# A change to a kernel

A Trainium2 kernel in raw Bass. Each change is traced through the code before it is run; then its result is given, and at the end why.

## The inputs

From the reference program:

~~~python
D_MODEL = 1024
BATCH = 1
SEQ = 256
DEPTH = 1
HEAD_DIM = 64
RWKV_HEADS = 6
RWKV_W = RWKV_HEADS * HEAD_DIM
D_DECAY_LORA = 64
D_AAA_LORA = 64
D_GATE_LORA = 128
RWKV_SPLITS = (RWKV_W, RWKV_W, RWKV_W, D_DECAY_LORA, D_AAA_LORA, D_GATE_LORA)
RWKV_COLS = sum(RWKV_SPLITS)
GN_EPS = 64e-5
NSA_Q_HEADS = 6
NSA_KV_GROUPS = 2
NSA_Q_PER_KV = NSA_Q_HEADS // NSA_KV_GROUPS
NSA_W = NSA_Q_HEADS * HEAD_DIM
NSA_KV_W = NSA_KV_GROUPS * HEAD_DIM
NSA_N_BRANCH = 3
NSA_SPLITS = (NSA_W,) + (NSA_KV_W,) * 6 + (NSA_Q_HEADS * NSA_N_BRANCH,)
NSA_COLS = sum(NSA_SPLITS)
CMP_LEN = 32
CMP_STRIDE = 16
CMP_HIDDEN = 128
SEL_LEN = 64
SEL_TOPK = 16
WINDOW = 512
Q_BLOCK = 64
FORCED_BONUS = 1e3
NEG_INF = -1e30
S5_GROUPS = 16
S5_CH = 16
S5_W = S5_GROUPS * S5_CH
S5_STATE = 64
DT_MIN = 0.001
DT_MAX = 0.1
D_MIX = RWKV_W + NSA_W + S5_W
N_IN = RWKV_COLS + NSA_COLS + S5_W
D_FF = 2816
CONV_W = 3
PLE_DIM = 256
NORM_EPS = 1e-6
DEPTH_2 = 2
N_POOL_LAYERS = DEPTH_2 // 2
ATTN_BLOCK = 128
def setup_inputs(seed=0):
    out = dict(first_inputs(seed))
    for name, value in second_inputs(seed + 1).items():
        if name != "x":
            out[name + "_2"] = value
    return out
def setup_inputs(seed=0):
    import zlib
    import numpy as np
    out = dict(_drawn_inputs(seed))
    spreads = {}
    factors = {'post_mix_norm': 3.738,
     'pre_ffn_norm': 3.498,
     'post_ffn_norm': 4.765,
     'rw_k_k': 7.73,
     'rw_k_a': 4.228,
     'rw_gn_w': 4.828,
     'rw_gn_b': 4.522,
     'cmp_pe_k': 64.0,
     'cmp_pe_v': 8.0,
     's5_lam_re': 64.0,
     's5_lam_im': 25.6,
     's5_log_dt': 26.544,
     's5_b_re': 36.896,
     's5_b_im': 35.752,
     's5_c_re': 36.808,
     's5_c_im': 36.28,
     'conv_b': 3.578,
     'ple_norm': 8.0,
     'ada_b_2': 3.27,
     'norm1_g_2': 7.089,
     'norm2_g_2': 4.892,
     'pool_scale_2': 3.654,
     'kv_norm_g_2': 8.0,
     'kv_ada_b_2': 8.0,
     'ffn_conv_b_2': 8.0}
    for name, (base, spread) in spreads.items():
        noise = np.random.default_rng([zlib.crc32(name.encode()), seed]).standard_normal(out[name].shape)
        drawn = base * np.exp(spread * noise) if base else spread * noise
        out[name] = __import__('jax').numpy.asarray(drawn.astype(out[name].dtype))
    for name, factor in factors.items():
        out[name] = (out[name] * factor).astype(out[name].dtype)
    return out
~~~

## The kernel

This version passes the check below. Parts that the changes do not touch are left out, as marked.

~~~python
import itertools
import math
from contextlib import ExitStack
import concourse.bass as bass
from concourse import mybir
F32 = mybir.dt.float32
F32R = mybir.dt.float32r
ALU = mybir.AluOpType
ACT = mybir.ActivationFunctionType
AX = mybir.AxisListType
P = 128
T = 256
D = 1024
KT = D // P
FF = 2816
FT = FF // P
# ... lines 17 to 50 left out
    def settle(self):
        for signal, value in self.open.values():
            self.eng.wait_ge(signal, value)
        self.open = {}
def two_block_kernel(nc, a, out):
    ctx = ExitStack()
    with ctx:
# ... lines 58 to 119 left out
            flat = arena[:, off:off + n]
            return flat if len(dims) == 1 else shaped(flat, *dims)
        def parts(name, off, *dims):
            assert off + math.prod(dims) <= ARENA
            return place(name, ARENA0 + off, F32R, *dims)
        banks = ctx.enter_context(nc.psum_tensor("banks", [P, BANKS, 512], F32))
        xtok = at(0, 2, D)
        stage = at(2048, 6, P)
        ptok = at(2816, 2, T)
        zs = at(0, RW_TILES, T)
        kcs = at(2816, 4, T)
        kd = at(3840, 4, T)
        qT = at(4864, 3, T)
        vtok = at(5632, 2, T)
        gate = at(6144, 2, 18)
        uT = at(6208, 2, T)
        lora_w = at(6720, 384)
        g2_w = at(7104, 384)
        cw2 = at(7488, 3, HD)
        M0 = 7680
        tabC, tabS = at(M0, 8, T), at(M0 + 2048, 8, T)
        BT = at(M0 + 4096, 2, 2, P)
        CT = at(M0 + 4608, 2, 2, P)
        wglu = at(M0 + 5120, 2, 512)
        s5w = at(M0 + 6144, 2, 5, 2, T)
        s5v = at(M0 + 11264, 24, 8)
        bfull = at(M0 + 11456, 2, 8, 16)
        bmul = at(M0 + 11712, 2, 8, 16)
        bdup = at(M0 + 11968, 2, 8, 2, 16)
        cdup = at(M0 + 12480, 2, 2, P)
        ygel = at(M0 + 12992, 2, T)
        s5g = at(M0 + 13504, 2, T)
        powr = at(M0 + 14016, 2, 8)
        ptmp = at(M0 + 14032, 2, 8, P)
        assert M0 + 16080 <= ARENA
        nsc = at(M0 + 17664, 2, 2, T)
        gate_rows = ygel[0:18, 0, :]
        npt = at(M0 + 18688, 2, 4, P)
        NB = M0 + 15312
        otok = at(M0 + 14480, 2, 384)
        chid = at(NB, P)
        hid = at(NB + 768, 2, 32)
        kcT = at(NB + 896, 2, NCMP)
        vbd = at(NB + 928, 2, 3, HD)
        csc = at(NB + 1312, 2, 6, 32)
        cst = at(NB + 1696, 2, 4, 6)
        nst = at(NB + 1744, 4, 4, 2)
        cpt = (at(M0 + 14032, 2, P), at(NB + P, 2, P))
        hidv = at(M0 + 14288, 2, 3, 32)
        W = [at(M0 + 768 * i, 3, T) for i in range(12)]
        TM = [[at(M0 + 768 * i, 2, 3, P) for i in range(6)] + [at(M0 + 15360 + 768 * i, 2, 3, P) for i in range(3)],
              [at(o, 2, 3, P) for o in (2816, 3584, 4352, 5664, 6432, M0 + 17664, M0 + 18432)] +
              [place("hn_a", HN, F32, 2, 3, P), place("hn_b", HN + KT * T, F32, 2, 3, P)]]
        KEEP = [[at(M0 + 12288 + 768 * i, 2, 3, P) for i in range(4)],
                [TM[0][4], TM[0][5], TM[1][7], at(768, 2, 3, P)]]
        tok4 = [at(M0 + 9216, 4, 3, P), at(5664, 4, 3, P)]
        AM = [at(M0 + 10752, 3, 2, P), place("am_1", HN + KT * T, F32, 3, 2, P)]
        AU = [at(M0 + 11520, 3, 2, P), at(1536, 3, 2, P)]
        EB, HB = at(M0, 4, 3, P), at(M0 + 1536, 4, 3, P)
        ST = at(2816, 7, 3, P)
        Pend = at(5632, 3, 8)
        assert M0 + 17664 <= ARENA
# ... lines 182 to 188 stand in the diff
        assert 13312 + FT * T <= HI0
        ct = at(5632, 2, 2, T)
        eT = at(8192, KT, T)
        eb, sqb, yb = at(6656, KT, T), at(8704, KT, T), at(10752, KT, T)
        pu = at(10240, KT, T)
        pv = at(12288, 2, D)
        dk, dv, dq = at(0, 2, 6, T), at(3072, 2, 2, 3, T), at(6144, 2, 6, T)
        late_sums = at(0, 512)
        dsc = [shaped(late[:, 6 * T:9 * T], 2, 3 * P), at(9216, 2, 6 * P)]
        dpt = [(at(18808, 3, P), shaped(late[:, 9 * T:9 * T + 3 * P], 3, P)), (at(10752, 6, P), at(11520, 6, P))]
        attn = at(12288, KT, T)
        dst = at(14336, 4, 3, 2)
        hn2 = at(14400, KT, T)
        hn2_lo, hn2_hi = parts("hn2_lo", 14400, KT, T), parts("hn2_hi", 16448, KT, T)
        assert 18496 + 39 * KT <= 18808 and 18808 + 3 * P <= HI0
        late_pad = at(18496, KT, 39)
        outt = at(0, 2, D)
        dint = at(12288, 2, T)
        wide_sb = at(12800, T)
        def rows(x, pat, **k):
            return x.rearrange(pat, **k)
        vecs = [("pre_mix", rows(a["pre_mix_norm"], "l (j p) -> (l j) p", p=P)),
                ("post_mix", rows(a["post_mix_norm"], "l (j p) -> (l j) p", p=P)),
                ("pre_ffn", rows(a["pre_ffn_norm"], "l (j p) -> (l j) p", p=P)),
                ("post_ffn", rows(a["post_ffn_norm"], "l (j p) -> (l j) p", p=P)),
                ("ple_norm", rows(a["ple_norm"], "l (j p) -> (l j) p", p=P)),
                ("norm1", rows(a["norm1_g_2"], "l (j p) -> (l j) p", p=P)),
                ("norm2", rows(a["norm2_g_2"], "l (j p) -> (l j) p", p=P)),
                ("kv_norm", rows(a["kv_norm_g_2"], "(j p) -> j p", p=P)),
                ("final", rows(a["final_g_2"], "(j p) -> j p", p=P)),
                ("c", rows(a["c_2"], "l (j p) -> (l j) p", p=P)),
                ("pool_scale", rows(a["pool_scale_2"], "l (j p) -> (l j) p", p=P)),
                ("mu", rows(a["shift_mu"], "l (j p) -> (l j) p", p=P)),
                ("w0", rows(a["rw_w0"], "l (j p) -> (l j) p", p=P)),
                ("a0", rows(a["rw_a0"], "l (j p) -> (l j) p", p=P)),
                ("k_k", rows(a["rw_k_k"], "l (j p) -> (l j) p", p=P)),
                ("k_a", rows(a["rw_k_a"], "l (j p) -> (l j) p", p=P)),
                ("r_k", rows(a["rw_r_k"], "l (j p) -> (l j) p", p=P)),
                ("gn_w", rows(a["rw_gn_w"], "l (j p) -> (l j) p", p=P)),
                ("gn_b", rows(a["rw_gn_b"], "l (j p) -> (l j) p", p=P)),
                ("pe_k", rows(a["cmp_pe_k"], "l (j q) d -> (l j) (q d)", q=2)),
                ("pe_v", rows(a["cmp_pe_v"], "l (j q) d -> (l j) (q d)", q=2)),
                ("s5_d", rows(a["s5_d"], "l (j p) -> (l j) p", p=P)),
                ("lam_re", rows(a["s5_lam_re"], "l (j g) n -> (l j) (g n)", g=2)),
                ("lam_im", rows(a["s5_lam_im"], "l (j g) n -> (l j) (g n)", g=2)),
                ("ada_b", rows(a["ada_b_2"], "l (j p) -> (l j) p", p=P)),
                ("kv_ada_b", rows(a["kv_ada_b_2"], "(j p) -> j p", p=P)),
                ("conv_w", rows(a["conv_w"], "l w (j p) -> (l w j) p", p=P)),
                ("conv_b", rows(a["conv_b"], "l (j p) -> (l j) p", p=P)),
                ("fconv_w", rows(a["ffn_conv_w_2"], "l w (j p) -> (l w j) p", p=P)),
                ("fconv_b", rows(a["ffn_conv_b_2"], "l (j p) -> (l j) p", p=P))]
        row0, n = {}, 0
        for name, src in vecs:
            row0[name] = n
            n += src.shape[0]
        assert n <= 6 * P
        row0["log_dt"] = 6 * P
        def col(name, i=0):
            return par[:, row0[name] + i:row0[name] + i + 1]
        def cols(name, n, i=0):
            return par[:, row0[name] + i:row0[name] + i + n]
        omm, hw0, ha0, omka = (lambda i: drv[:, i:i + 1]), (lambda i: drv[:, 11 + i:12 + i]), \
            (lambda i: drv[:, 14 + i:15 + i]), (lambda i: drv[:, 17 + i:18 + i])
        eps_col, gn_eps_col = drv[:, 20:21], drv[:, 22:23]
        def mc(layer, which, i):
            j = 48 * layer + 8 * which + i
            return mod[:, j:j + 1]
# ... lines 256 to 292 left out
        for f in range(3):
# ... lines 294 to 297 left out
            for m in range(4):
                for i in range(3):
                    chunk_src["down", f, m, i] = k256(ffn_down[f], m, 8 * i, min(8 * i + 8, FT))
# ... lines 301 to 333 left out
        def given_back(job):
# ... lines 335 to 346 left out
            if job[0] == "uu" and job[1] > 0:
                return sem("act_split"), FT * job[1] + job[2] + 1
# ... lines 349 to 372 left out
        conv_base = [0, 2 * FT, 3 * FT]
# ... lines 374 to 384 left out
        def _(pe):
# ... lines 386 to 407 left out
                return bank
            def opened(job):
                bank = next_bank()
                numbered(job, bank)
                return banks[:, bank, :]
            def held_back():
                bank = next_bank()
                held.add(bank)
                return bank
            def gathered(i):
                numbered(("acc", i), held_back())
            begun = set()
            def in_turn(key):
                if key not in chunk_no:
                    slot = len(chunk_no) % SLOTS
                    chunk_no[key] = len(chunk_no)
                    landed_count[slot] += 16 * len(chunk_src[key])
                    chunk_landed[key] = (landed[slot], landed_count[slot])
                    if key in split:
                        split_no[key] = len(split_no)
            def chunk(key):
                if key not in begun:
                    in_turn(key)
                    begun.add(key)
                    if key == early[0]:
                        pe.wait_ge(sem("early_hi"), 1)
                    elif key in early:
                        pe.wait_ge(sem("early_lo"), early.index(key))
                    elif key in split:
                        pe.wait_ge(sem("lo_ready"), split_no[key] + 1)
                    else:
                        pe.wait_ge(*chunk_landed[key])
                used_at[key] = job_no[current[0]]
                chunk_used[key] = (psum_ready, used_at[key] + 1)
                if key in split or key in early:
                    k, n = KT if key in early else chunk_src[key][0].shape[1], 0
                    n = chunk_flat(key)[0].shape[1] // k
                    return [shaped(part, k, n) for part in chunk_flat(key)[1:]]
                return chunk_view(key)
            def copied(job):
                pe.wait_ge(*freed(job))
            def mm(o, l, r, start=True, stop=True, **k):
                return nc.tensor.matmul(o, l, r, start=start, stop=stop, **k)
            def close(ins, jobs=1):
                ins.then_inc(psum_ready, jobs)
            def turn(job, pieces):
                b, off = opened(job), 0
                for src in pieces:
                    n, m = src.shape[0], src.shape[1]
                    last = nc.tensor.transpose(b[0:m, off:off + n], src, ident[0:n, 0:n])
                    off += n
                close(last)
            def tile(job, key, c0, rhs, part=0, kts=KT, m=P, first=None, n=T):
                b = opened(job)
                w = chunk(key)[part]
                for k in range(kts):
                    if first:
                        first(k)
                    l = w[:, k, c0:c0 + m]
                    last = mm(b[0:m, 0:n], l, rhs[:, k, :], start=(k == 0), stop=(k == kts - 1))
                close(last)
            def three_passes(o, w, x, start, stop):
                (w_lo, w_hi), (x_lo, x_hi) = w, x
# ... lines 471 to 476 stand in the diff
                for k in range(KT):
                    last = three_passes(b[0:m, 0:T], [v[:, k, c0:c0 + m] for v in w], [v[:, k, :] for v in x],
                                        k == 0, k == KT - 1)
                close(last)
            def split_rows(job, outs, key, x):
                b = opened(job)
                w = chunk(key)
                for cols_, cut in outs:
                    for k in range(KT):
                        last = three_passes(b[:, cols_], [v[:, k, cut] for v in x], [v[:, k, :] for v in w],
                                            k == 0, k == KT - 1)
                close(last)
            def steadied(o, n):
                for _ in range(n):
                    mm(o[:, 0:T], steady[:, :], steady[:, :].unsqueeze(1).broadcast_to([P, 2, P]))
            def first_tiles(rnd, jobs, x, ks=tuple(range(KT)), ms=None, norm=None, idle=0):
                low, high = x
                todo = []
                if norm is not None:
                    b_ms = opened(("ms", norm[0]))
                for job, key, c0 in jobs:
                    b = opened(job)[:, 0:T]
                    todo.append((b, [v[:, :, c0:c0 + P] for v in chunk(key)]))
                steadied(todo[0][0], idle)
                for n, k in enumerate(ks):
                    pe.wait_ge(sem("x_high"), KT * (rnd + 1) + n + 1)
                    for b, (w_lo, w_hi) in todo:
                        mm(b, w_hi[:, k, :], high[:, k, :], start=(n == 0), stop=False)
                        mm(b, w_lo[:, k, :], high[:, k, :], start=False, stop=False)
                for t, (b, (_, w_hi)) in enumerate(todo):
                    for n, k in enumerate(ks):
                        if t == 0:
                            pe.wait_ge(sem("x_split"), KT * (rnd + 1) + n + 1)
                        if t == 0 and n == KT - 1 and norm is not None:
                            mean_square_of(norm[0], b_ms, norm[1], (0,))
                        if t == len(todo) - 1 and n == KT - 1 and ms is not None:
                            gathered(ms)
                        last = mm(b, w_hi[:, k, :], low[:, k, :], start=False, stop=(n == KT - 1))
                    close(last, 2 if ms is not None and t == len(todo) - 1 else 1)
            def mean_square_of(i, b, sq, ks):
                for k in ks:
                    if i == 2:
                        pe.wait_ge(sem("squares_summed"), 1)
                    elif i in SUMMED and k == 0:
                        copied(("acc", i))
                    elif i in SUMMED:
                        pe.wait_ge(sem("squares"), square_base[i] + k + 1)
                    elif k % 2 == 0 or k == KT - 1:
                        pe.wait_ge(sem("squares"), square_base[i] + (1, 1, 2, 2, 3, 3, 4, 5)[k])
                    for s in range(2):
                        last = mm(b[:, s:s + 1], sq[:, k, s * P:s * P + P], ones_mean[:, 0:1],
                                  start=(k == s == 0), stop=(k == KT - 1 or i == 2), skip_group_check=True)
                if ks[-1] == KT - 1 or i == 2:
                    close(last)
                    if i in SUMMED:
                        held.remove(bank_no["acc", i])
            def spread(i, scratch=True):
                for x in range(3 if scratch else 0):
                    opened(("xs", i, x))
                b = opened(("wd", i))
                if i in (3, 5, 6, 7, 8):
                    steadied(b, 5)
                pe.wait_ge(sem("rs_small"), NORM_ORDER.index(i) + 1)
# ... lines 540 to 551 left out
            def last_tile(job, key, x, ms):
# ... lines 553 to 557 left out
                for k in range(KT):
                    last = three_passes(b[:, 0:T], [v[:, k, 128:256] for v in w], [v[:, k, :] for v in x],
# ... lines 560 to 569 left out
            def ada(n=1):
                for _ in range(n):
                    if ada_left:
# ... lines 573 to 582 left out
                        for k in range(KT):
# ... lines 584 to 588 left out
                            last = mm(banks[q:q + 32, ADA_BANK, :], x, w[:, k % 4, :],
                                      start=(first and k < 4), stop=(final and k >= 4), tile_position=(0, q),
                                      skip_group_check=True)
# ... lines 592 to 620 left out
            for k in range(KT):
                pe.wait_ge(sem("x_high"), k + 1)
                for b, (_, w_hi) in todo:
                    mm(b, w_hi[:, k, :], hn_hi[:, k, :], start=(k == 0), stop=False)
            for k in range(KT):
                pe.wait_ge(sem("x_split"), k + 1)
                for b, (_, w_hi) in todo:
                    mm(b, w_hi[:, k, :], hn_lo[:, k, :], start=False, stop=False)
            pe.wait_ge(sem("first_lo"), 1)
            for b, (w_lo, _) in todo:
                for k in range(KT):
                    last = mm(b, w_lo[:, k, :], hn_hi[:, k, :], start=False, stop=(k == KT - 1))
# ... lines 633 to 703 left out
            def compressed_scores():
# ... lines 705 to 707 left out
                for s in range(2):
                    halves = [opened(("cs", s, x)) for x in range(2)]
                    for i in range(3):
                        for x, b in enumerate(halves):
# ... lines 712 to 818 left out
            def gram(name, s):
                lw, rw = {"N": (7, 6), "L": (6, 7), "MT": (8, 6), "Rb": (7, 9), "Rk": (8, 9)}[name]
                cut = slice(s * P, s * P + P)
                halves = [(opened((name, s, p)), slice(64 * p, 64 * p + 64)) for p in range(2)]
                for c in range(3):
                    for b, q in halves:
# ... lines 825 to 900 left out
            def outputs(s):
# ... lines 902 to 904 left out
                for c in range(3):
                    for p in range(2):
                        last = mm(b[64 * p:64 * p + 64, c * P:c * P + P], AU[s][:, c, 1, p * HD:p * HD + HD],
                                  KEEP[s][1][:, p, c, :], start=(c == 0), stop=False, skip_group_check=True)
                for c in range(3):
                    for p in range(2):
                        last = mm(b[64 * p:64 * p + 64, c * P:c * P + P], tok4[s][:, 3, c, p * HD:p * HD + HD],
                                  KEEP[s][2][:, p, c, :], start=False, stop=False, skip_group_check=True)
                copied(("st", 3 if s == 0 else 6))
                copied(("rt", s))
                for q in range(max(1, 4 * s), 4 * s + 4):
                    for c in range(3):
                        o = c * P + 32 * (q % 4)
                        last = mm(b[:, o:o + 32], ST[:, q - 1, c, :], W[9][:, c, 32 * q:32 * q + 32],
                                  start=False, stop=(q == 4 * s + 3), skip_group_check=True)
# ... lines 920 to 983 left out
                copied(("oT", c))
            pe.wait_ge(sem("gn_rec"), 1)
            for c, b in enumerate(gw_banks):
                for s in range(2):
                    for p in range(2):
                        last = mm(b[p * HD:p * HD + HD, s * P:s * P + P],
                                  gn_small[:, 1, c, s, p:p + 1].broadcast_to([P, HD]), ident[:, :])
                close(last)
            def spread_kept(i):
                kept = [held_back() for _ in range(4)]
                for x in range(3):
                    numbered(("xs", i, x), kept[x])
                numbered(("wd", i), kept[3])
                pe.wait_ge(sem("rs_small"), NORM_ORDER.index(i) + 1)
                for s in range(2):
                    last = mm(banks[:, kept[3], s * P:s * P + P], rs_of(i)[:, 2 + s:3 + s].broadcast_to([P, P]), ident[:, :])
                close(last, 4)
                return kept
            projection(0, "out", "out", (hn_lo, hn_hi), (1, sqb), (3, 4, 5, 6, 7, 0, 1, 2))
            ple(2)
            kept = spread_kept(1)
            down_used = [0]
            def last_turn(s, k):
                pe.wait_ge(sem("h_gained"), k + 1)
                o = P * (k % 4)
                return nc.tensor.transpose(last_banks[s, k // 4][:, o:o + P], h_last[:, k, s * P:s * P + P], ident[:, :])
            last_banks = {}
            def ffn(f, first, ms):
                tiles = [((nm, f, 2 * i + x), (nm, f, i), 128 * x) for i in range(FT // 2) for nm in ("ug", "uu")
                         for x in range(2)]
                begin = 4 if f else 3
                first_tiles(first, tiles[:begin], (hn_lo, hn_hi), norm=None if f else (2, sqb), idle=8 if f else 0)
                if f == 0:
                    for bank in kept:
                        held.remove(bank)
                    turn_of[0] = kept[0]
                    spread(2, False)
                    ada_columns()
                for t in tiles[begin:]:
                    split_tile(*t, (hn_lo, hn_hi))
                for m in range(4):
                    if f == 0 and m == 2:
                        b = opened(("ms", 4))
                        pe.wait_ge(sem("eb_sum"), 1)
                        for s in range(2):
                            last = mm(b[:, s:s + 1], hn[:, 0, s * P:s * P + P], ones_mean[:, 0:1], start=(s == 0),
                                      skip_group_check=True)
                        close(last)
                    if f == 0 and m == 3:
                        spread(4, False)
                    if m == 0:
                        gathered(ms[0])
                    outs = [opened(("down", f, 2 * m + i)) for i in range(2)]
                    if m == 3:
                        current_job = current[0]
                        b_ms = opened(("ms", ms[0]))
                        current[0] = current_job
                    for c in range(3):
                        key = ("down", f, m, c)
                        w = chunk(key)
                        n = chunk_src[key][0].shape[1]
                        for i in range(2):
                            for k in range(n):
# ... lines 1047 to 1054 stand in the diff
                            current_job = current[0]
                            for x in range(2):
                                for s in range(2):
                                    last_banks[s, x] = opened(("fin", s, x))
                            current[0] = current_job
                            for k in (0, 1, 2, 4, 5):
                                for s in range(2):
                                    last_turn(s, k)
                        if c < 2:
                            last.then_inc(sem("down_used"), 1)
                            down_used[0] += 1
                            chunk_used[key] = (sem("down_used"), down_used[0])
                            used_at[key] = job_no["down", f, 2 * m] - 0.5
                if f < 2:
                    mean_square_of(ms[0], b_ms, ms[1], (0, 6, 7))
                    spread(ms[0])
                else:
                    mean_square_of(ms[0], b_ms, ms[1], (0, 6))
                    for s in range(2):
                        last_turn(s, 6)
                    mean_square_of(ms[0], b_ms, ms[1], (7,))
                    for k in (3, 7):
                        for s in range(2):
                            close(last_turn(s, k))
            ple(3)
            pe.wait_ge(sem("steady_ready"), 1)
            ffn(0, 1, (3, sqb))
            projection(2, "pg", "pleg", (hn_lo, hn_hi), (5, sqb), idle=13)
            def grouped(gq):
                for i in range(2):
                    copied(("pi", 2 * gq + i))
                for s in range(2):
                    b = opened(("pv", gq, s))
                    w = chunk(("pgrp", 0))[0]
                    for k in range(2):
                        t = 2 * gq + k
                        last = mm(b[:, 0:T], pu[:, t, s * P:s * P + P], w[:, t, :], start=(k == 0), stop=(k == 1))
                    close(last)
            def pooled(gq):
                for m in (2 * gq, 2 * gq + 1):
                    b = opened(("pp", m))
                    if m == 6:
                        steadied(b, 12)
                    if m == 2 * gq:
                        for s in range(2):
                            copied(("pv", gq, s))
                    mm(b[:, 0:BAND0], pv[:, 0, m * P:m * P + P], bands[:, gq, 0:BAND0], stop=False, skip_group_check=True)
                    close(mm(b[:, P:T], pv[:, 1, m * P:m * P + P], bands[:, gq, BAND0:BAND0 + P], start=False,
                             skip_group_check=True))
            tiles = [(("pi", m), ("pin", m // 2), 128 * (m % 2)) for m in range(8)]
            first_tiles(3, tiles[:4], (hn_lo, hn_hi), idle=9)
            split_tile(*tiles[4], (hn_lo, hn_hi))
            pe.wait_ge(sem("bands_ready"), 1)
            grouped(0)
            split_tile(*tiles[5], (hn_lo, hn_hi))
            grouped(1)
            pooled(0)
            split_tile(*tiles[6], (hn_lo, hn_hi))
            pooled(1)
            grouped(2)
            split_tile(*tiles[7], (hn_lo, hn_hi))
            pooled(2)
            grouped(3)
# ... lines 1118 to 1126 left out
            def values(c, br, s):
                b = opened(("dv", c, br, s))
                w = chunk(("kv", 12 + 4 * br + c))
                for k in range(KT):
                    last = three_passes(b[:, 0:T], [v[:, k, s * P:s * P + P] for v in (hn_lo, hn_hi)],
# ... lines 1132 to 1170 left out
            def dil_values(i):
# ... lines 1172 to 1181 left out
                for kt in range(s + 1):
                    for br in range(3):
                        for x in range(2):
                            col_ = HD * (2 * (hp % 2) + x)
                            last = mm(b[64 * x:64 * x + 64, 0:P], dv[:, c % 2, kt, br, col_:col_ + HD],
                                      dpt[s][x][:, 3 * kt + br, :], start=(kt == br == 0), stop=(kt == s and br == 2),
                                      skip_group_check=True)
                pe.wait_ge(sem("dil_rec"), i + 1)
                for x in range(2):
                    last = mm(b[64 * x:64 * x + 64, P:2 * P], dst[:, i % 4, 2, x:x + 1].broadcast_to([P, HD]), ident[:, :],
                              skip_group_check=True)
# ... lines 1193 to 1206 left out
            def out_passes(m, bank, ks):
                w = chunk(("do", m // 2))
                cut = slice(128 * (m % 2), 128 * (m % 2) + 128)
                for k in ks:
                    last = three_passes(banks[:, bank, 0:T], [v[:, k, cut] for v in w], (hn_lo[:, k, :], hn_hi[:, k, :]),
# ... lines 1212 to 1303 left out
        def _(pool):
# ... lines 1305 to 1336 left out
            raw, low, high = chunk_flat(early[0])
            pool.wait_ge(sem("early_hi"), 1)
            led.emit(g.tensor_tensor(low, raw, high.bitcast(F32), ALU.subtract), sem("first_lo"))
# ... lines 1340 to 1421 left out
            def low_parts(keys):
                for key in keys:
                    raw, low, high = chunk_flat(key)
                    pool.wait_ge(sem("hi_ready"), split_no[key] + 1)
                    led.emit(g.tensor_tensor(low, raw, high.bitcast(F32), ALU.subtract), sem("lo_ready"))
# ... lines 1427 to 1457 left out
        def _(dve):
# ... lines 1459 to 1463 left out
            def modulation_before(job):
                while ada_jobs and job_no[ada_jobs[0]] < job_no[job]:
# ... lines 1466 to 1473 left out
                    if aj[1]:
                        settle()
                        l, sc = 1, 4
                        stt(gsc[:, 32:40], mod[:, 48 * l + 8 * sc:48 * l + 8 * sc + 8], 1.0, cols("norm2", 8, 8), ADD, MUL,
# ... lines 1478 to 1490 left out
            def stt(o, x, s, y, op0, op1, signal=None, value=None):
                led.emit(v.scalar_tensor_tensor(out=o, in0=x, scalar=s, in1=y, op0=op0, op1=op1), signal, value)
# ... lines 1493 to 1497 left out
            def low_part(n, low, x, high):
                dve.wait_ge(sem("x_high"), KT + n + 1)
                tt(low, x, high.bitcast(F32), SUB, sem("x_split"))
# ... lines 1501 to 1523 left out
            def scaled_parts(i, gain, rnd, high, low, signal, shift=None, slots=None):
                wide, x = slots or norm_scale(i)
                n = len(x)
                for step in range(KT + n - 1):
                    if step < KT:
# ... lines 1529 to 1531 left out
                        stt(x[k % n], h[:, k, :], gain(k), wide, MUL, MUL, signal)
                    if step >= n - 1:
# ... lines 1534 to 1536 left out
                        if shift is None:
                            tt(low[:, k, :], y, high[:, k, :].bitcast(F32), SUB, sem("x_split"))
                        else:
                            stt(low[:, k, :], y, mod[:, shift + k:shift + k + 1], high[:, k, :].bitcast(F32), ADD, SUB,
# ... lines 1541 to 1547 left out
            def early_low(c):
                raw, low, high = chunk_flat(early[c])
                dve.wait_ge(sem("early_hi"), c + 1)
                tt(low, raw, high.bitcast(F32), SUB, sem("early_lo"))
# ... lines 1552 to 1575 left out
            stt(cond[:, :], cond[:, :], 1.0, cols("c", 8), ADD, MUL)
# ... lines 1577 to 1589 left out
            stt(z(5), z(4), -6.28125, z(3), MUL, ADD)
            settle()
            stt(z(5), z(4), -(2 * math.pi - 6.28125), z(5), MUL, ADD)
# ... lines 1593 to 1597 left out
            stt(z(6), z(5), math.pi / 2, z(6), ADD, ADD)
# ... lines 1599 to 1623 left out
            for i in range(RW_TILES):
                b = take(("rw", i))
                dve.wait_ge(sem("shift_own"), i + 1)
                stt(zs[:, i, 1:T], b[:, 0:T - 1], col("mu", i), zs[:, i, 1:T], MUL, ADD, *freed(("rw", i)))
# ... lines 1628 to 1676 left out
            def s5_y(j):
                b, q = take(("y5", j)), slice(32 * (j % 4), 32 * (j % 4) + 32)
                f = j // 4
                stt(ygel[q, f, :], uT[q, f, :], par[q, row0["s5_d"] + f:row0["s5_d"] + f + 1], b[q, 0:T], MUL, ADD,
                    *freed(("y5", j)))
            slopes6 = nsa_slopes(6)
            def nsa_bias(i):
# ... lines 1684 to 1688 left out
                stt(nsc[:, u, :, 0:nk], dist[:, s, 0:nk].unsqueeze(1).broadcast_to([P, 2, nk]), -slopes6[hh],
# ... lines 1690 to 1693 left out
            def nsa_out(i):
# ... lines 1695 to 1702 left out
                stt(o, b[:, 0:HD], nst[:, i % 4, 3, 0:1], o, MUL, ADD)
                settle()
                stt(o, b[:, HD:2 * HD], nst[:, i % 4, 3, 1:2], o, MUL, ADD, *freed(("nv", i)))
# ... lines 1706 to 1726 left out
            for j in range(8):
# ... lines 1728 to 1741 left out
                elif j == 4:
# ... lines 1743 to 1749 left out
                    for s in range(2):
                        stt(cst[:, s, 3, :], cst[:, s, 2, :], row_ok[:, s:s + 1], gate[:, s, 0::3], MUL, MUL)
# ... lines 1752 to 1762 left out
            for i in range(3, 12):
# ... lines 1764 to 1804 left out
                elif i == 9:
# ... lines 1806 to 1812 left out
                    for c in range(3):
                        stt(W[5][:, c, :], rr[:, c, :], col("r_k", c), kk_[:, c, :], MUL, MUL,
                            sem("bonus_in") if c == 2 else None)
                    tt(W[7], W[4], W[3], MUL)
                    stt(W[6].rearrange("p a b -> p (a b)"), W[4].rearrange("p a b -> p (a b)"), -1.0,
# ... lines 1818 to 1873 left out
            def block(q):
                s, r = q // 4, q % 4
                b = three(take(("H", s, r)))
                for c in range(3):
                    o = ST[:, 0, c, :] if q == 0 else HB[:, r, c, :]
                    stt(o, b[:, c, :], Pend[:, c, q:q + 1], head_ones[:, :], MUL, MUL,
# ... lines 1880 to 1890 left out
            def state(q):
                b = three(take(("st", q)))
                for c in range(3):
                    stt(ST[:, q, c, :], b[:, c, :], Pend[:, c, q:q + 1], HB[:, q % 4, c, :], MUL, ADD,
# ... lines 1895 to 1921 left out
            for c in range(3):
                stt(gw[c], zs[:, c, :], col("gn_w", c), gw[c], MUL, MUL)
            settle()
            for c in range(3):
                stt(gw[c], gw[c], col("gn_b", c), W[11][:, c, :], ADD, ADD)
# ... lines 1927 to 1931 left out
            def add_normed_split(i, gain, y, rnd, high, low, next_gain=None):
                wide, x = norm_scale(i)
                scaled = []
                for k in range(KT + 2):
                    if k < KT:
                        if k >= 3:
                            dve.wait_ge(sem("x_split"), KT * (rnd + 1) + k - 2)
                        stt(x[k % 3], y[:, k, :], col(gain, k), wide, MUL, MUL)
                        scaled.append(led.count["dve_own"])
                    if 1 <= k <= KT:
                        own_done(scaled[k - 1])
                        tt(x[(k - 1) % 3], h[:, k - 1, :], x[(k - 1) % 3], ADD, sem("h_ready"))
                    if k >= 2:
                        dve.wait_ge(sem("h_copied"), KT * (rnd - 1) + k - 1)
                        if next_gain is None:
                            tt(low[:, k - 2, :], x[(k - 2) % 3], high[:, k - 2, :].bitcast(F32), SUB, sem("x_split"))
                        else:
                            stt(low[:, k - 2, :], x[(k - 2) % 3], col(next_gain, k - 2), high[:, k - 2, :].bitcast(F32),
                                MUL, SUB, sem("x_split"))
            def ffn(f):
                W0, B0, n = (row0["conv_w"], row0["conv_b"], 44) if f == 0 else \
                    (row0["fconv_w"] + 66 * (f - 1), row0["fconv_b"] + 22 * (f - 1), 22)
                def in_psum(j):
                    return bank_of(("ug", f, j))[:, T:2 * T] if f == 0 else bank_of(("uu", f, j))[:, 0:T]
                def product(j):
                    u = j % 2
                    dve.wait_ge(sem("gate_act"), FT * f + j + 1)
                    if f:
                        take(("uu", f, j))
                    else:
                        placed(("uu", f, j))
                    other, y = ct[:, u, 1 if f == 0 else 0, :], in_psum(j)
                    tt(act_hi[:, j, :], other, y, MUL)
                    tt(y, other, y, MUL, sem("act_ready"))
                def act_low(j):
                    dve.wait_ge(sem("act_ready"), FT * f + j + 1)
                    tt(act_lo[:, j, :], in_psum(j), act_hi[:, j, :].bitcast(F32), SUB, sem("act_split"))
                def convolved(x, j, between=None):
                    nm = ("ug", "uu")[x]
                    b = take((nm, f, j))
                    if f == 0:
                        tt(b[:, 0:T], b[:, 0:T], wide_sb, MUL, sem("normed"))
                        if between is not None:
                            act_low(between)
                    dve.wait_ge(sem("conv_own"), conv_base[f] + (4 * (j // 2) + 2 * x + j % 2 if f == 0 else j) + 1)
                    t = ct[:, j % 2, x, :]
                    w = W0 + 22 * x + j
                    stt(t[:, 1:T], b[:, 0:T - 1], par[:, w + n:w + n + 1], t[:, 1:T], MUL, ADD)
                    first_tap = led.count["dve_own"]
                    if f and between is not None:
                        act_low(between)
                    dve.wait_ge(sem("dve_own"), first_tap)
                    stt(t[:, 2:T], b[:, 0:T - 2], par[:, w:w + 1], t[:, 2:T], MUL, ADD,
                        *((sem("conv_done"),) if f == 0 and x == 0 else freed((nm, f, j))))
                if f == 0:
                    dve.wait_ge(*freed(("wd", 2)))
                for j in range(0, FT, 2):
                    convolved(0, j, j - 1 if j else None)
                    convolved(0, j + 1)
                    if f == 0:
                        convolved(1, j)
                    product(j)
                    if f == 0:
                        convolved(1, j + 1, j)
                    else:
                        act_low(j)
                    product(j + 1)
                    if f == j == 0:
                        modulation_before(("uu", 0, 2))
                act_low(FT - 1)
# ... lines 2002 to 2007 stand in the diff
            def modulated(i, n, rnd, low, high, shift, **k):
                return scaled_parts(i, lambda k: gsc[:, 8 * n + k:8 * n + k + 1], rnd, high, low, sem("x_scaled"), shift, **k)
            for k in range(1, 6):
                add_square(1, k, sqb)
            add_normed_split(1, "post_mix", yb, 1, hn_hi, hn_lo, "pre_ffn")
            placed(("ms", 2))
            rec(rs_of(2)[:, 2:4], rs_of(2)[:, 0:2], sem("rs_small"))
            ffn(0)
            dve.wait_ge(sem("eb_squares"), 4)
            for n in (4, 2, 1):
                tt(hn[:, 0:n, :], hn[:, 0:n, :], hn[:, n:2 * n, :], ADD, sem("eb_sum") if n == 1 else None)
                settle()
            dve.wait_ge(sem("late_consts"), 1)
            for br, low in ((1, 3), (2, 15)):
                m = bdist[:, br, :, :]
                led.emit(v.tensor_scalar(m.bitcast(mybir.dt.int32), dint.bitcast(mybir.dt.int32), low, None,
                                         ALU.bitwise_and))
            settle()
            for br in (1, 2):
                m = bdist[:, br, :, :]
                ts(m, m.bitcast(mybir.dt.int32), 1.0, ALU.min, FAR, MUL)
            settle()
            for br in (1, 2):
                tt(bdist[:, br, :, :], bdist[:, br, :, :], dist[:, :, :], ALU.max)
            wide, _ = norm_scale(4)
            for k in range(KT):
                stt(eb[:, k, :], eb[:, k, :], col("ple_norm", k), wide, MUL, MUL, sem("eb_scaled"))
            for k in range(1, 6):
                add_square(3, k, sqb)
            add_normed_split(3, "post_ffn", yb, 2, hn_hi, hn_lo)
            dve.wait_ge(sem("h_copied"), 2 * KT)
            settle()
            gated = []
            for m in range(KT + 1):
                if m < KT:
                    dve.wait_ge(sem("pg_act"), m + 1)
                    g = bank_of(("pg", m))[:, 0:T]
                    stt(g, g, 1.0, eb[:, m, :], ADD, MUL)
                    gated.append((g, led.count["dve_own"]))
                if m:
                    g, n = gated[m - 1]
                    own_done(n)
                    stt(h[:, m - 1, :], g, 0.5, h[:, m - 1, :], MUL, ADD, sem("h_ready"))
                if m >= 4:
                    add_square(5, m - 3, sqb)
            dve.wait_ge(sem("gains"), 4)
            modulated(5, 0, 3, hn_lo, hn_hi, 0)
            def grouped(gq):
                b = take(("pv", gq, 1))
                copy(pv[:, 1, gq * T:gq * T + T], b[:, 0:T], *freed(("pv", gq, 1)))
            def pooled(m):
                dve.wait_ge(sem("pp_scaled"), m + 1)
                low_part(32 + m, eT_lo[:, m, :], bank_of(("pp", m))[:, T:2 * T], eT_hi[:, m, :])
            grouped(0)
            grouped(1)
            for m in range(4):
                pooled(m)
            grouped(2)
            pooled(4)
            pooled(5)
            grouped(3)
            pooled(6)
            pooled(7)
            for m in range(8):
                b = take(("po", m))
                stt(h[:, m, :], b[:, 0:T], mc(0, 2, m), h[:, m, :], MUL, ADD, *freed(("po", m)))
# ... lines 2074 to 2083 left out
            def dil_bias(i):
# ... lines 2085 to 2088 left out
                for job, brs in (("da", (0, 1)), ("db", (2,))) if s else (("da", (0, 1, 2)),):
                    for x in range(2):
                        b = take((job, i, x))
                        for n, br in enumerate(brs):
                            stt(dsc[s][:, x, br * nk:br * nk + nk], bdist[:, br, s, 0:nk],
# ... lines 2094 to 2131 left out
            for m in range(8):
                b = take(("dw", m))
                stt(h[:, m, :], b[:, 0:T], mc(1, 2, m), h[:, m, :], MUL, ADD, *freed(("dw", m)))
# ... lines 2135 to 2148 left out
        def _(act_):
# ... lines 2150 to 2162 left out
            def reach(job, limit=99):
                sums_before(job)
                while high_done[0] < len(split_order) and limit:
# ... lines 2166 to 2181 left out
                    raw, _, high = chunk_flat(key)
                    af(high, raw, ACT.Identity, sem("hi_ready"))
# ... lines 2184 to 2208 left out
            def high_parts(i, n, high, bias=lambda k: None, slots=None):
                x = slots or norm_slots(i)
                for k in range(KT):
                    act_.wait_ge(sem("x_scaled"), KT * n + k + 1)
                    high_part(high[:, k, :], x[k % len(x)], **({} if bias(k) is None else {"bias": bias(k)}))
# ... lines 2214 to 2221 left out
            def early_high(c):
# ... lines 2223 to 2225 left out
                raw, _, high = chunk_flat(early[c])
                af(high, raw, ACT.Identity, sem("early_hi"))
# ... lines 2228 to 2404 left out
            def modulate(i, n, high, sh, slots=None):
                high_parts(i, n, high, lambda k: mod[:, sh + k:sh + k + 1], slots)
            def ffn(f):
                W0, B0, n = (row0["conv_w"], row0["conv_b"], 44) if f == 0 else \
                    (row0["fconv_w"] + 66 * (f - 1), row0["fconv_b"] + 22 * (f - 1), 22)
                def own(x, j):
# ... lines 2411 to 2417 left out
                    if j >= 2:
                        act_.wait_ge(sem("act_ready" if x or f else "gate_act"), FT * f + j - 1)
# ... lines 2420 to 2432 left out
                for j in range(0, FT, 2):
# ... lines 2434 to 2458 left out
            act_.wait_ge(psum_ready, job_no["uu", 0, FT - 1] + 1)
# ... lines 2460 to 2621 left out
~~~

## The check

Each version is built for the chip and then run in the instruction-level simulator with its race detector on. The run must end, and the outputs must be finite and agree with the reference within bounds. A version can fail by a data race, a semaphore race, a deadlock, NaN or inf, wrong values, a read of memory that it has not written, or a refusal by the build. The simulator fills memory that was never written with NaN and refuses most reads of bytes that still belong to an earlier tile. The race detector takes semaphore waits and drains, with what follows from them, as order. Queue order serves between TensorE's matmuls and transposes, except in the row-tile case below; on another engine it does not order a compute instruction's write after an earlier compute instruction's read, whatever the distance. It also counts as data races, when nothing orders them, two engines on one PSUM bank and 32-partition quadrant, reads included; two matmuls from different row tiles of one tiling mode into one bank and quadrant; and two Pool instructions in which different Q7 cores both read or both write the same 16 partitions, the cores being counted from each operand's start partition. A wait on an engine's compute instruction covers its earlier compute instructions. Most reads of SBUF or PSUM bytes last written under another tensor's name are refused, padding included.

## Change 1, to the kernel above

~~~diff
--- before.py
+++ after.py
@@ -182,7 +182,8 @@
         HI0 = ARENA - HI_SLOTS * SLOT
         ring_hi = parts("ring_hi", HI0, HI_SLOTS, SLOT)
         act = at(0, FT, T)
-        act_lo, act_hi = parts("act_lo", 0, FT, T), parts("act_hi", 13312, FT, T)
+        act_pair = parts("act_pair", 0, 2, 13312)[:, :, 0:FT * T].rearrange("p a (t n) -> p a t n", n=T)
+        act_lo, act_hi = act_pair[:, 0], act_pair[:, 1]
         early_pair = parts("early_hi", M0 + 6144, 2, SLOT)
         early_hi = [early_pair[:, 0, :], early_pair[:, 1, :], parts("early_third", M0 + 17664, 1, SLOT)[:, 0, :]]
         eT_lo, eT_hi = parts("eT_lo", 8192, KT, T), parts("eT_hi", 0, KT, T)
@@ -471,6 +472,10 @@
                 mm(o, w_hi, x_hi, start=start, stop=False)
                 mm(o, w_hi, x_lo, start=False, stop=False)
                 return mm(o, w_lo, x_hi, start=False, stop=stop)
+            def two_passes(b, w, pair, high, start, stop):
+                w_lo, w_hi = w
+                mm(b, w_hi, pair, start=start, stop=False, skip_group_check=True)
+                return mm(b[:, T:2 * T], w_lo, high, start=False, stop=stop, skip_group_check=True)
             def split_tile(job, key, c0, x, m=P):
                 b = opened(job)
                 w = chunk(key)
@@ -1047,8 +1052,13 @@
                                 t = 8 * c + k
                                 if m == 0 and i == 0:
                                     pe.wait_ge(sem("act_split"), FT * f + t + 1)
-                                last = three_passes(outs[i][:, 0:T], [v[:, k, i * P:i * P + P] for v in w],
-                                                    (act_lo[:, t, :], act_hi[:, t, :]), t == 0, t == FT - 1)
+                                halves = [v[:, k, i * P:i * P + P] for v in w]
+                                if f and 2 * m + i < 7:
+                                    last = two_passes(outs[i], halves, act_pair[:, :, t, :], act_hi[:, t, :],
+                                                      t == 0, t == FT - 1)
+                                else:
+                                    last = three_passes(outs[i][:, 0:T], halves, (act_lo[:, t, :], act_hi[:, t, :]),
+                                                        t == 0, t == FT - 1)
                             if c == 2:
                                 close(last, 2 if m == i == 0 else 1)
                         if f == 2 and (m, c) == (3, 1):
@@ -2002,6 +2012,9 @@
                 if f:
                     for m in range(8):
                         b = take(("down", f, m))
+                        if m < 7:
+                            stt(h[:, m, :], b[:, T:2 * T], mc(f - 1, 5, m), h[:, m, :], MUL, ADD)
+                            settle()
                         stt(h[:, m, :], b[:, 0:T], mc(f - 1, 5, m), h[:, m, :], MUL, ADD, *freed(("down", f, m)))
                         if 2 <= m <= 6:
                             add_square(7 if f == 1 else 9, m - 1, hn)
~~~

### Trace

1. Hunks in order.
 - `act_lo`, `act_hi` become two slices of one F32R tensor `act_pair`, row 2 x 13312, at arena offset 0.
 - New helper `two_passes`: one matmul over all 512 columns of a bank, one over columns T:2T.
 - PE `ffn`, down loop: for `f` 1 and 2 and tiles 0 to 6, the helper replaces `three_passes`.
 - DVE `ffn`: for `m < 7` an added `stt` reads `b[:, T:2*T]` and updates `h[:, m, :]`, then `settle()`, then the old `stt`. No semaphore is added.

2. Addresses. The first slice covers elements 0 to 5631. The second covers 13312 to 18943. The old tensors started at 0 and 13312 with 22*256 = 5632 elements, so the bytes are identical. `assert 13312 + FT * T <= HI0` still stands, so no element used reaches `ring_hi`.

3. Does the larger declared tensor fit? `parts` asserts 0 + 26624 <= ARENA. `npt = at(M0 + 18688, 2, 4, P)` is an arena slice ending at 7680 + 18688 + 1024 = 27392, and `TM` has one ending at 7680 + 18432 + 768 = 26880. Both lie beyond 26624 and are used in the passing kernel. The declared tail overlaps the ring only nominally; the slice `[:, :, 0:FT * T]` keeps every access off it. The size closes.

4. Shapes. `parts(...)` gives [P, 2, 13312]; after the slice the last dim is 5632 and splits into 22 by 256. `act_pair[:, 0]` is [P, 22, 256], as before. `act_hi[:, j, :].bitcast(F32)` takes a contiguous row of 256 of the same width. The old names are still the ones `product` and `act_low` use.

5. Who writes the bytes under the new name? `tt(act_hi[:, j, :], other, y, MUL)` and `tt(act_lo[:, j, :], ..., SUB, sem("act_split"))` both write through `act_pair`. PE reads `act_pair[:, :, t, :]`, which is exactly lo row t (256t to 256t+255) and hi row t (13312+256t onward). For t = 0 these are 0..255 and 13312..13567; t = 11 gives 2816..3071 and 16128..16383; t = 21 gives 5376..5631 and 18688..18943. All are written for each f before the read, by the next step's wait. The rows of other tensors that lie between the two halves are not named by the pattern.

6. Order of the reads. `pe.wait_ge(sem("act_split"), FT * f + t + 1)` still stands before the call in m = 0, i = 0. For f = 1, t = 0 it is 23; for f = 2, t = 21 it is 66. `act_low(j)` waits `act_ready` at FT*f + j + 1, whose increment follows the `act_hi` write on DVE, so a wait on it covers the earlier instruction. Both halves are therefore complete. Later tiles i = 1 and m > 0 come after in PE order.

7. Is the matmul legal? The moving operand is [P, 2, 256], 512 elements with a middle step of 13312, which fits a 16-bit step. The partition still comes from dim 0. Output is `outs[i]`, which `opened` returns as `banks[:, bank, :]`, [P, 512] fp32, 2048 bytes, one bank. The Trainium skill's PSUM page allows an output up to one bank of 512 fp32. A 3-D moving operand against a 2-D output already occurs in `steadied`, and 512 columns occur in the ADA matmul.

8. Accumulation bits. At t = 0 the wide matmul has start=True: it clears the bank's bits and overwrites all 512 columns. The second matmul on T:2T has start=False and finds those bits set, so it adds. For t = 1 to 21 both add. Could the second pass overwrite or a stale upper half survive? Neither: the first wide write covers both halves. The two `outs` are separate banks, so i = 1 does not clear i = 0 when c changes.

9. Arithmetic. Pair index 0 is low, so columns 0:T hold sum w_hi*x_lo. Columns T:2T hold sum w_hi*x_hi + w_lo*x_hi. `chunk` returns `chunk_flat(key)[1:]`, low then high, and `w_lo, w_hi = w` matches. The sum of both halves is what `three_passes` produced.

10. Stop flags. Columns 0:T never see stop=True. The PSUM page says `last_mm` has no observable effect on hardware. For the group check, both calls pass skip_group_check=True; `pooled` similarly leaves columns 0 to P-1 without a stop and they feed the later pooling output. Nothing printed rejects such a read.

11. Completion. `last` is the second matmul of t = 21, and `close(last, ...)` increments `psum_ready` on it. Matmuls complete in order, so both halves are ready at `take(("down", f, m))`. The count is unchanged: 2 for m == i == 0, else 1. `down_used` rides on the last matmul for i = 1, after all readers of that chunk.

12. Tile selection. PE uses `f and 2 * m + i < 7`: m = 0 gives tiles 0, 1; m = 2 gives 4, 5; m = 3, i = 0 gives 6; i = 1 gives 7, three passes. DVE uses `m < 7` under `if f:`. Tile 7 reads only 0:T, which is the only part written. The sets agree, and f = 0 keeps the old form on both sides.

13. DVE additions. First `stt`: one PSUM tensor input, one SBUF input, [P,1] scalar, SBUF output; legal. It carries no signal; elsewhere `led.count["dve_own"]` is read straight after such an unsignalled `stt`, so it counts on DVE's own semaphore. Could the second `stt` read stale `h[:, m, :]`? `settle()` waits on every open value before it is issued, closing both the read-after-write and the write-after-read. For m = 0, 3 and 6 the same sequence holds; m = 7 has only the old one.

14. Can `settle()` hang or be met by a foreign increment? It waits on signals of instructions already issued by DVE, the previous tile's `freed` value among them. `nsa_out` signals with `freed(...)` as well, and `settle()` is called throughout DVE. The body of `add_square` is left out, so its signal is not visible; that is the residual doubt.

15. Could another engine see half-updated `h`? The only signal for tile m remains `freed(("down", f, m))` on the second `stt`, so a consumer gated by it sees the final value. The ACT lines that square `h` and produce `h_gained` are left out. The bank is released by the same increment, after both reads: the first read is covered by `settle()`. No other engine is shown touching T:2T of a down bank during this.

16. Weighing. The riskiest new access is the in-place second update of `h[:, m, :]` together with the upper-half read; `settle()` and the `freed` signal on the last `stt` close it. The wide read of `act_pair` is closed by the `act_split` wait. No fault is met in the printed lines, so the forecast is a pass, with small doubt left on hidden ledger and squaring lines.

Verdict before the run: it passes the check (chance of passing: 86 in 100).

### Result

The version passed the check. It also gave the right result on a Trainium2 chip.

## Why change 1 passed

A near version read memory that it had not written, or went out of bounds:

~~~text
RuntimeError: Attempt to read data for sbuf tensor act_pair (id: 59) accessed memory that's potentially conflicting with
  - act_lo (line 108, 
~~~

From that version to this one:

~~~diff
--- before.py
+++ after.py
@@ -183,6 +183,6 @@
         ring_hi = parts("ring_hi", HI0, HI_SLOTS, SLOT)
         act = at(0, FT, T)
-        act_lo, act_hi = parts("act_lo", 0, FT, T), parts("act_hi", 13312, FT, T)
         act_pair = parts("act_pair", 0, 2, 13312)[:, :, 0:FT * T].rearrange("p a (t n) -> p a t n", n=T)
+        act_lo, act_hi = act_pair[:, 0], act_pair[:, 1]
         early_pair = parts("early_hi", M0 + 6144, 2, SLOT)
         early_hi = [early_pair[:, 0, :], early_pair[:, 1, :], parts("early_third", M0 + 17664, 1, SLOT)[:, 0, :]]
~~~

The easiest place to break was the name under which the activation bytes are written. `two_passes` reads both halves in one matmul through `act_pair[:, :, t, :]`, while DVE writes with `tt(act_hi[:, j, :], other, y, MUL)` and `tt(act_lo[:, j, :], ...)`. The line that keeps it right is `act_lo, act_hi = act_pair[:, 0], act_pair[:, 1]`: writers and reader then use one tensor.

The near version kept `parts("act_lo", 0, FT, T), parts("act_hi", 13312, FT, T)` beside `act_pair`. The bytes were the same, but the simulator refused the read: "Attempt to read data for sbuf tensor act_pair" conflicting with "act_lo". The rule is the check's own: most reads of SBUF or PSUM bytes last written under another tensor's name are refused. The message shows it.

The other risks close too. The wide start matmul covers all 512 columns, so by the PSUM page the second pass finds the bits set and adds. `act_split` orders both halves before the first read. PE and DVE both choose tiles 0 to 6. `settle()` stands between the two updates of `h[:, m, :]`, and only the second signals `freed`.

The trace in hindsight. Step 5 decided it: it names the writers and finds them writing through `act_pair`.

Step 10 says of `pooled` that it leaves "columns 0 to P-1 without a stop", and the code bears this out: the first matmul there passes `stop=False` and the second writes only `P:T`.

Steps 14 and 15 rested on left-out lines: `add_square` and the ACT readers of `h`. The pass settles both doubts for the simulator, and the chip gave the right result.

To carry over. When a change adds one access pattern spanning two buffers that had their own tensor names, check that those bytes are last written through the same tensor as the new read, even where the addresses are identical.
